# A change to a kernel

A Trainium2 kernel in Tile. Each change is traced through the code before it is run; then its result is given, and at the end why.

## The inputs

From the reference program:

~~~python
D_MODEL = 1024
BATCH = 1
SEQ = 256
DEPTH = 2
POOL_WIDTH = D_MODEL // 4
POOL_WINDOWS = (2, 4, 8, 16)
POOL_GROUPS = len(POOL_WINDOWS)
POOL_GROUP_DIM = POOL_WIDTH // POOL_GROUPS
CONV_WIDTH = D_MODEL // 4
CONV_K = 3
HEAD_DIM = 64
ATTN_HEADS = 8
ATTN_WIDTH = ATTN_HEADS * HEAD_DIM
ROPE_DIM = HEAD_DIM // 4
ROPE_THETA = 500000.0
MOBA_BLOCK = 256
MOBA_TOPK = 3
Q_CHUNK = 32
N_BRANCH = 3
IN_WIDTH = POOL_WIDTH + 3 * CONV_WIDTH + 3 * ATTN_WIDTH + N_BRANCH * D_MODEL
D_FF = -(-8 * D_MODEL // (3 * 256)) * 256
EPS = 1e-6
NEG = -1e30
POS_OFFSET_MAX = 1024
CHUNK = 64
Q_BLOCK = 128
MLA_HEADS = 8
DIFF_HEADS = 4
FOX_HEADS = 4
D_MIX = (MLA_HEADS + DIFF_HEADS + FOX_HEADS) * HEAD_DIM
MLA_Q_RANK = 384
MLA_KV_RANK = 256
MLA_NOPE = 64
MLA_ROPE = 32
MLA_V = HEAD_DIM
DIFF_QK = HEAD_DIM // 2
DIFF_V = HEAD_DIM
DIFF_ROT = DIFF_QK // 4
DIFF_W = DIFF_HEADS * HEAD_DIM
FOX_W = FOX_HEADS * HEAD_DIM
N_EXPERTS = 16
N_GROUPS = 4
GROUP_SIZE = N_EXPERTS // N_GROUPS
def setup_inputs(seed=0):
    out = dict(first_inputs(seed))
    for name, value in second_inputs(seed + 1).items():
        if name != "x":
            out[name + "_2"] = value
    return out
def setup_inputs(seed=0):
    import zlib
    import numpy as np
    out = dict(_drawn_inputs(seed))
    spreads = {}
    factors = {'q_norm_w': 4.896,
     'k_norm_w': 3.933,
     'mla_q_norm_g_2': 8.0,
     'mla_kv_norm_g_2': 6.269,
     'diff_lam_q1_2': 3.51,
     'diff_lam_k1_2': 6.007,
     'diff_subln_g_2': 2.831}
    for name, (base, spread) in spreads.items():
        noise = np.random.default_rng([zlib.crc32(name.encode()), seed]).standard_normal(out[name].shape)
        drawn = base * np.exp(spread * noise) if base else spread * noise
        out[name] = jnp.asarray(drawn.astype(out[name].dtype))
    for name, factor in factors.items():
        out[name] = (out[name] * factor).astype(out[name].dtype)
    return out
~~~

## The kernel

This version passes the check below. Parts that the changes do not touch are left out, as marked.

~~~python
import math
from contextlib import ExitStack
from itertools import chain
import numpy as np
import concourse.bass as bass
import concourse.tile as tile
from concourse import mybir
from concourse._compat import with_exitstack
F32 = mybir.dt.float32
F32R = mybir.dt.float32r
BF16 = mybir.dt.bfloat16
I32 = mybir.dt.int32
AF = mybir.ActivationFunctionType
OP = mybir.AluOpType
AX = mybir.AxisListType
PSUM = bass.MemoryType.PSUM
P = 128
T = 256
D = 1024
KD = D // P
L = 2
EPS = 1e-6
LN_EPS = 1e-5
ALPHA = (2 * L) ** 0.25
D_FF = 2816
NFF = D_FF // P
IN_W = 5632
IN2_W = 2212
N_EXP = 16
D_EXP = 512
SLOTS = 64
NPAIR = N_EXP // 2
CW = {}
# ... lines 34 to 38 left out
CONST_W = _o
CONST_KEEP = CW["causal"][0]
def const_array():
    c = np.zeros((P, CONST_W), np.float32)
    def put(name, v):
        o, w = CW[name]
        c[:, o:o + w] = v
# ... lines 46 to 64 left out
def kernel_body(ctx: ExitStack, tc: tile.TileContext, A, const, out):
    nc = tc.nc
    V, S, G, PE = nc.vector, nc.scalar, nc.gpsimd, nc.tensor
    ctx.enter_context(tc.manual_schedule(engines={mybir.EngineType.PE}))
    cst = ctx.enter_context(tc.tile_pool(name="cst", bufs=1))
    units = ctx.enter_context(tc.tile_pool(name="units", bufs=1))
    tmp = ctx.enter_context(tc.tile_pool(name="tmp", bufs=6))
    sml = ctx.enter_context(tc.tile_pool(name="sml", bufs=5))
    pmm = ctx.enter_context(tc.tile_pool(name="pmm", bufs=4, space=PSUM))
    pat = ctx.enter_context(tc.tile_pool(name="pat", bufs=4, space=PSUM))
    cnt = [0]
    def nm(s):
        cnt[0] += 1
        return f"{s}_{cnt[0]}"
    def t512(dt=F32):
        return tmp.tile([P, 512], dt, tag="t", name=nm("t"))
    def small(w):
        return sml.tile([P, w], F32, tag=f"s{w}", name=nm("s"))
    def mm_bank():
        return pmm.tile([P, 512], F32, tag="mm", name=nm("mm"))
    def at_bank():
        return pat.tile([P, 512], F32, tag="at", name=nm("at"))
    steps, posts = [], []
    def pump(n=1):
        while posts:
            posts.pop(0)()
        while n and steps:
            if next(steps[0], False) is False:
                steps.pop(0)
            else:
                n -= 1
    def behind(ins, gen):
        while True:
            with tc.issue_after(ins.ins):
                more = next(gen, False)
            if more is False:
                return
            yield
    def later(post):
        post()
        yield
    def finish():
        while posts or steps:
            pump()
    side = []
    def pace(*insts):
        while side:
            with ExitStack() as es:
                for inst in insts:
                    es.enter_context(tc.issue_after(inst.ins))
                if next(side[0], False) is not False:
                    return
            side.pop(0)
    def in_turn(*gens):
        gens = list(gens)
        while gens:
            for g in list(gens):
                if next(g, False) is False:
                    gens.remove(g)
                else:
                    yield
    def together(*gens):
        gens = list(gens)
        while gens:
            gens = [g for g in gens if next(g, False) is not False]
            if gens:
                yield
    U_STATE, U_NAT, U_HL, U_YHL, U_SPLIT, U_PROB = 0, 14, (1, 2), (3, 4), (5, 6, 7), (15, 16)
    RING_START = (17, 18, 19, 20, 21, 15, 16, 3, 4, 8, 10, 17, 18, 19, 20, 21)
    RING_ATT = (17, 18, 19, 20, 21)
    RING_FF = (17, 18, 19, 20, 21, 15, 16)
    U_ADA, U_ADA_FF = (11, 13), (3, 4)
    RING_MIX = (17, 18, 19, 20, 21)
    RING_MOE = (8, 10, 11, 0, 12, 13, 9, 17, 18, 19, 20, 21, 5, 6, 7, 3, 4)
    UNIT = {8: 2560}
    def unit(u, name, dt=F32):
        return units.tile([P, UNIT.get(u, 2048)], dt, tag=f"u{u}", name=nm(name))
    def carve(t):
        o = [0]
        def take(*shape):
            n = int(np.prod(shape))
            a = t[:, o[0]:o[0] + n]
            o[0] += n
            assert o[0] <= t.shape[1], (o[0], t.shape)
            if len(shape) == 2:
                a = a.rearrange("p (a b) -> p a b", a=shape[0])
            elif len(shape) == 3:
                a = a.rearrange("p (a b c) -> p a b c", a=shape[0], b=shape[1])
            return a
        return take
    class HL:
        def __init__(self, us, name):
            self.t = [unit(u, name, F32R).rearrange("p (k n) -> p k n", n=512)[:, 0:4] for u in us]
        def __getitem__(self, k):
            return self.t[k // 4][:, k % 4]
    ring = {"units": RING_ATT, "at": 0}
    ahead = {}
    def use_ring(us):
        ring["units"], ring["at"] = us, 0
    def oldest(us):
        n = ring["at"] % len(ring["units"])
        old = [u for u in ring["units"][n:] + ring["units"][:n] if u in us]
        return tuple(u for u in us if u not in old) + tuple(dict.fromkeys(old))
    def slot(name="raw"):
        u = ring["units"][ring["at"] % len(ring["units"])]
        ring["at"] += 1
        return unit(u, name)
    def raw(src, k, n, keep=False):
        key = (src.tensor.name, src.offset, str(src.ap))
        if key in ahead:
            return ahead.pop(key)
        v = slot()[:, :k * n].rearrange("p (k n) -> p k n", k=k)
        nc.sync.dma_start(v, src)
        if keep:
            ahead[key] = v
        return v
    def wview(w, l, r0, r1, c0, c1):
        return w[l, r0:r1, c0:c1].rearrange("(k p) n -> p k n", p=P)
    def k_chunks(w, l, K, c0, c1, keep=False):
        step = max(1, 2048 // (c1 - c0))
        return [(k0, raw(wview(w, l, k0 * P, min(K, k0 + step) * P, c0, c1), min(step, K - k0), c1 - c0, keep))
                for k0 in range(0, K, step)]
    def c_chunk(w, l, r0, r1, c):
        return raw(wview(w, l, r0, r1, c, c + 256), (r1 - r0) // P, 256)
    nsplit = [0]
    splits = list(U_SPLIT)
    def more_splits(us):
        n = nsplit[0] % len(splits)
        splits[:] = us + splits[n:] + splits[:n]
        nsplit[0] = 0
    def fewer_splits(us):
        n = nsplit[0] % len(splits)
        splits[:] = [u for u in splits[n:] + splits[:n] if u not in us]
        nsplit[0] = 0
    early, held = {}, []
    def split_early(src):
        early[src.tensor.name, src.offset, str(src.ap)] = split(src)
    def split(src):
        key = (src.tensor.name, src.offset, str(src.ap))
        if key in early:
            return early.pop(key)
        k, n = src.shape[1], src.shape[2]
        u = unit(splits[nsplit[0] % len(splits)], "split", F32R)
        nsplit[0] += 1
        h = u[:, :k * n].rearrange("p (k n) -> p k n", k=k)
        lo = u[:, 1024:1024 + k * n].rearrange("p (k n) -> p k n", k=k)
        with ExitStack() as es:
            if held:
                for inst in held.pop():
                    es.enter_context(tc.issue_after(inst.ins))
            S.copy(h, src)
            V.tensor_sub(lo, src, h)
        return h, lo
    def ws_tile(rawv, m, x, k0=0, ps=None, first=True, last=True):
        K = rawv.shape[1]
        h, lo = split(rawv[:, :, m * P:(m + 1) * P])
        if ps is None:
            ps = mm_bank()
        for k in range(K):
            PE.matmul(ps, h[:, k], x[k0 + k], start=first and k == 0, stop=False)
            PE.matmul(ps[:, :T], lo[:, k], x[k0 + k][:, :T], start=False, stop=last and k == K - 1)
        return ps
    def ws_tiles(tiles, x):
        sp = [split(r[:, :, m * P:(m + 1) * P]) for r, m in tiles]
        pss = [mm_bank() for _ in tiles]
        K = tiles[0][0].shape[1]
        for k in range(K):
            for ps, (h, lo) in zip(pss, sp):
                PE.matmul(ps, h[:, k], x[k], start=k == 0, stop=False)
                PE.matmul(ps[:, :T], lo[:, k], x[k][:, :T], start=False, stop=k == K - 1)
        return pss
    def fold(ps, dst):
        b = t512()
        return S.copy(b[:, :T], ps[:, T:]), V.tensor_add(dst, ps[:, :T], b[:, :T])
    def xs_part(ps, chunks, x, n, K, pumps=0):
        step = max(1, 1024 // n)
        for kc, v in chunks:
            for k0 in range(0, v.shape[1], step):
                kk = min(step, v.shape[1] - k0)
                h, lo = split(v[:, k0:k0 + kk])
                for i in range(2):
                    for j in range(kk):
# ... lines 247 to 252 left out
                        PE.matmul(ps[i][:, :n], xl, h[:, j], start=False, stop=z)
                    pump((pumps + i) // 2)
    def xs_gemm(chunks, x, n, pumps=0):
        ps = [mm_bank(), mm_bank()]
        xs_part(ps, chunks, x, n, chunks[-1][0] + chunks[-1][1].shape[1], pumps)
        return ps
    def to_hl(dst, src):
        S.copy(dst[:, :T], src)
        V.tensor_sub(dst[:, T:], src, dst[:, :T])
    con = cst.tile([P, CONST_KEEP], F32, name="con")
# ... lines 263 to 265 left out
    def C(name):
        o, w = CW[name]
        return con[:, o:o + w]
    ident = C("ident")
    cols = cst.tile([P, 2 * P], F32, name="cols")
    COL = {}
    row = [0]
    def stage_rows(eng, name, ap, n):
        r, m = row[0], ap.shape[0]
        for l in range(m // n):
            COL[f"{name}{l}"] = r + l * n
        eng.dma_start(stage[r // P][r % P:r % P + m, :], ap)
        row[0] = r + m
    def rows(ap):
        return ap.rearrange("l (k p) -> (l k) p", p=P)
# ... lines 281 to 288 left out
    posi = cst.tile([P, 2, 2], I32, name="posi")
# ... lines 290 to 292 left out
    def first_weights(k0):
        return [raw(wview(A["w_in"], 0, k0 * P, (k0 + 4) * P, 1024 + 512 * j, 1536 + 512 * j), 4, 512) for j in range(3)]
# ... lines 295 to 300 left out
    rbias = cst.tile([P, N_EXP], F32, name="rbias")
    fbias = cst.tile([P, L, 4], F32, name="fbias")
    rw = cst.tile([P, KD, N_EXP], F32, name="rw")
# ... lines 304 to 319 left out
    LN_NAMES = ["ln_in"] + [f"ln{j}_{l}" for j in (1, 2) for l in range(L)]
    NLR = 4 * len(LN_NAMES)
    LN_ROW = {}
# ... lines 323 to 346 left out
    pb = at_bank()
# ... lines 348 to 351 left out
    cs = cst.tile([P, KD], F32, name="cs")
    V.tensor_scalar_mul(cs, cact, 0.5)
    def mask_of(name):
        o = CW[name][0] - CONST_KEEP
        return masks[:, o:o + P]
    identb = cst.tile([P, P], BF16, name="identb")
    V.tensor_copy(identb, ident)
    causalb = cst.tile([P, P], BF16, name="causalb")
    V.tensor_copy(causalb, mask_of("causal"))
    chunkb = cst.tile([P, P], BF16, name="chunkb")
    V.tensor_copy(chunkb, mask_of("chunk"))
    beforeb = cst.tile([P, P], BF16, name="beforeb")
    V.tensor_copy(beforeb, mask_of("before"))
    ones = cst.tile([P, P], F32, name="ones")
    V.memset(ones, 1.0)
    onesb = cst.tile([P, P], BF16, name="onesb")
    V.memset(onesb, 1.0)
    epst = cst.tile([P, 3], F32, name="epst")
# ... lines 370 to 374 left out
        pb = at_bank()
# ... lines 376 to 379 left out
    def columns(i):
        pb = at_bank()
        PE.transpose(pb[:, :P], stage[i], ident)
        V.tensor_copy(cols[:, i * P:(i + 1) * P], pb[:, :P])
    columns(0)
    def col(name, i=0):
        return cols[:, COL[name] + i:COL[name] + i + 1]
    def colr(name, a, b):
        return cols[:, COL[name] + a:COL[name] + b]
    MAGIC_RSQRT = float(0x5f3759df - 2 ** 31)
    def rstd_small(dst, ms, scale, eps, w):
        v, t, y = small(w), small(w), small(w)
        ii = sml.tile([P, w], I32, tag=f"i{w}", name=nm("ii"))
        yi = sml.tile([P, w], I32, tag=f"i{w}", name=nm("yi"))
        V.tensor_scalar(v, ms, scale, eps, op0=OP.mult, op1=OP.add)
        V.tensor_scalar(ii, v.bitcast(I32), 1, None, op0=OP.logical_shift_right)
# ... lines 396 to 404 left out
    def warm(func, dep):
        S.activation(small(2)[:, 0:1], dep, func, scale=0.0, bias=epst[:, 1:2])
    def rstd_wide(ps, n):
        t = t512()
        y, z = t[:, :T], t[:, T:]
        S.activation(y, ps[:, :T], AF.Abs_reciprocal_sqrt, scale=1.0 / n, bias=epst[:, 0:1])
        V.scalar_tensor_tensor(z, ps[:, :T], n * EPS, y, op0=OP.add, op1=OP.mult)
        V.scalar_tensor_tensor(z, z, -0.5 / n, y, op0=OP.mult, op1=OP.mult)
        V.scalar_tensor_tensor(y, z, 1.5, y, op0=OP.add, op1=OP.mult)
        return y
# ... lines 415 to 429 left out
    def soft(ps, nh, scale, pt):
        mx, ng, sm, rs = small(4), small(4), small(4), small(4)
        V.reduce_max(mx[:, :nh], ps, axis=AX.X)
        V.tensor_scalar_mul(ng[:, :nh], mx[:, :nh], -scale)
        for h_ in range(nh):
            last_exp[0] = S.activation(pt[:, h_], ps[:, h_], AF.Exp, bias=ng[:, h_:h_ + 1], scale=scale, accum_out=sm[:, h_:h_ + 1])
        V.reciprocal(rs[:, :nh], sm[:, :nh])
        return rs
    def probs(sets, maskb, i, scale):
        n = P if i == 0 else T
        nh = len(sets[0][0])
        vs = [at_bank()[:, :nh * n].rearrange("p (h t) -> p h t", h=nh) for _ in sets]
        for a in range(nh):
            for v, (lhs, rhs, _) in zip(vs, sets):
                PE.matmul(v[:, a], lhs[a][:, i * P:(i + 1) * P], rhs[a][:, :n], start=True, stop=False)
            for v in vs:
                PE.matmul(v[:, a, n - P:], identb, maskb, start=False, stop=True)
        return [soft(v, nh, scale, pt) for v, (_, _, pt) in zip(vs, sets)]
    nprob = [0]
    def prob_unit():
        nprob[0] += 1
        return prob_views(unit(U_PROB[(nprob[0] - 1) % 2], "prob"))
    def prob_views(u):
        return u[:, 0:512].rearrange("p (h t) -> p h t", h=4), u[:, 512:1536].rearrange("p (h t) -> p h t", h=4)
    def attend(sets, ps, maskb, scale, E):
        rs = probs([(lhs, rhs, p[0]) for (lhs, rhs), p in zip(sets, ps)], maskb, 0, scale)
        for (p0, _), r in zip(ps, rs):
# ... lines 457 to 467 left out
        def product(heads, pts, evict):
            po = at_bank()
            for h, (v, _, _) in enumerate(heads):
                PE.matmul(po[64 * h:64 * h + 64, :T], v[:, 0], pts[h][:, :T], start=True, stop=False)
            for h, (v, _, _) in enumerate(heads):
                PE.matmul(po[64 * h:64 * h + 64, P:T], v[:, 1], pts[h][:, T:T + P], start=False, stop=True)
            evict(po)
# ... lines 475 to 491 left out
    NF = 28
    rsin = cst.tile([P, 2, NF], F32, name="rsin")
    rcos = cst.tile([P, 2, NF], F32, name="rcos")
# ... lines 495 to 515 left out
    lamt = cst.tile([P, L], F32, name="lamt")
    subc = cst.tile([P, L], F32, name="subc")
    rwg = cst.tile([P, L, KD, N_EXP], F32, name="rwg")
    rwb = cst.tile([P, L, N_EXP], F32, name="rwb")
    rws = cst.tile([P, L, N_EXP], F32, name="rws")
    lnrow = cst.tile([64, 512], F32R, name="lnrow")
    lnsel = cst.tile([64, NLR], F32R, name="lnsel")
# ... lines 523 to 547 left out
    mod = cst.tile([P, L, 48], F32, name="mod")
    def ada_out(l, j, ps):
        m = t512()[:, :P]
        V.tensor_copy(m, ps[:, :P])
        def post():
            PE.transpose(ps[:, P:T], m, ident)
            V.tensor_add(mod[:, l, 4 * j:4 * j + 4], ps[:, P:T:32], colr(f"b_ada{l}", 4 * j, 4 * j + 4))
        posts.append(post)
    def ada_pe(l, j, ch):
        ps = at_bank()
        for k0, r in ch:
            for k in range(k0, k0 + r.shape[1]):
                for q in range(4):
                    PE.matmul(ps[32 * q:32 * q + 32, :P], cs[:, k:k + 1].to_broadcast([P, 32]), r[:, k - k0, q * P:(q + 1) * P], start=k == 0, stop=k == KD - 1)
        ada_out(l, j, ps)
    def ada_side(l, us, jobs, gp=False):
        loads = {}
        def load(n, h_):
            if n < len(jobs):
                j = jobs[n][0]
                v = unit(us[h_], "ada").rearrange("p (k n) -> p k n", k=4)
                nc.gpsimd.dma_start(v, wview(A["w_ada"], l, 512 * h_, 512 * h_ + 512, 512 * j, 512 * j + 512))
                loads[n, h_] = v
# ... lines 571 to 597 left out
    def ada_end(l, j, acc):
        ps = at_bank()
        for q in range(4):
            PE.matmul(ps[32 * q:32 * q + 32, :P], ones[:, 0:32], acc[:, q * P:(q + 1) * P], start=True, stop=True)
        ada_out(l, j, ps)
    def modc(l, which, k):
        return mod[:, l, 8 * which + k:8 * which + k + 1]
    scw = cst.tile([P, 2 * L, KD], F32, name="scw")
    def norm_scale(acc=None):
        ps = at_bank()
        if acc is not None:
            PE.matmul(ps[:, :T], ones, acc, start=True, stop=False)
        for k in range(KD) if acc is None else (KD - 2, KD - 1):
            sq = t512()
            S.activation(sq[:, :T], xT[:, k], AF.Square)
            PE.matmul(ps[:, :T], ones, sq[:, :T], start=k == 0, stop=k == KD - 1)
        return rstd_wide(ps, D)
    def modulate(hl, l, which, wname, y, ks):
        sc_i, sh_i = (1, 0) if which == 0 else (4, 3)
        sw = scw[:, 2 * l + which]
        a, b = ks[0], ks[-1] + 1
        V.scalar_tensor_tensor(sw[:, a:b], mod[:, l, 8 * sc_i + a:8 * sc_i + b], 1.0, colr(f"{wname}{l}", a, b), op0=OP.add, op1=OP.mult)
        for k in ks:
            u = t512()
            sh = modc(l, sh_i, k)
            V.scalar_tensor_tensor(u[:, :T], xT[:, k], sw[:, k:k + 1], y, op0=OP.mult, op1=OP.mult)
            S.activation(hl[k][:, :T], u[:, :T], AF.Identity, bias=sh)
            V.scalar_tensor_tensor(hl[k][:, T:], u[:, :T], sh, hl[k][:, :T], op0=OP.add, op1=OP.subtract)
    def norm_T(l, which, wname, acc, fill):
        chunks = [k_chunks(A["w_ada"], l, KD, 512 * j, 512 * j + 512) for j in fill]
        need = 2 if which else 1
        ada_pe(l, fill[0], chunks[0])
        while len(posts) > 1:
            posts.pop(0)()
        y = norm_scale(acc)
        for j, ch in zip(fill[1:], chunks[1:]):
            ada_pe(l, j, ch)
            posts.pop(0)()
            need -= 1
            if need == 0:
                hl = HL(U_HL, "hl")
                modulate(hl, l, which, wname, y, range(KD))
        steps.append(later(posts.pop(0)))
        return hl
    st = [None]
    bs = [None]
    def stats(q, i=None, src=None, new=True, n=2):
        w = D // n
        if q == 0 and not i and new:
            bs[0] = small(64)[:, :12 * n].rearrange("p (i c) -> p i c", i=2)
        for i in range(2) if i is None else (i,):
            V.bn_stats(bs[0][:, i, 6 * q:6 * q + 6], src[i] if src else st[0][:, i, w * q:w * q + w])
    last_mv = [None]
    def norm_params():
        mv = last_mv[0] = small(4).rearrange("p (a b) -> p a b", a=2)
        for i in range(2):
            V.bn_aggr(mv[:, i], bs[0][:, i])
        y, h, z, rs, nb = small(2), small(2), small(2), small(2), small(2)
        S.activation(y, mv[:, :, 1], AF.Abs_reciprocal_sqrt, bias=epst[:, 2:3])
        V.tensor_scalar(h, mv[:, :, 1], LN_EPS, -0.5, op0=OP.add, op1=OP.mult)
        for i in range(2):
            V.scalar_tensor_tensor(z[:, i:i + 1], y[:, i:i + 1], h[:, i:i + 1], y[:, i:i + 1], op0=OP.mult, op1=OP.mult)
        V.scalar_tensor_tensor(rs, z, 1.5, y, op0=OP.add, op1=OP.mult)
        V.scalar_tensor_tensor(nb, mv[:, :, 0], -1.0, rs, op0=OP.mult, op1=OP.mult)
        return rs, nb
    def normalise(rs, nb, src=None):
        t = st[0]
        for q in range(2):
            sl = slice(512 * q, 512 * q + 512)
            a, b = (src[0], src[1]) if src and q else (t[:, 0, sl], t[:, 1, sl])
            last = (S.activation(t[:, 0, sl], a, AF.Identity, bias=nb[:, 0:1], scale=rs[:, 0:1]),
                    V.tensor_scalar(t[:, 1, sl], b, rs[:, 1:2], nb[:, 1:2], op0=OP.mult, op1=OP.add))
        return last
    def gain_bank(lname, v, q, pb=None):
        pb = pb or at_bank()
        r_ = LN_ROW[lname, v] + q
        PE.matmul(pb, lnsel[:, r_:r_ + 1].to_broadcast([64, P]), lnrow, start=True, stop=True)
        return pb
    def gains(lname, banks=()):
        t = st[0]
        if banks:
            banks = [gain_bank(lname, v, 0, b) for v, b in enumerate(banks)]
            yield
        for q in range(2):
            g_, b_ = banks if banks and q == 0 else [gain_bank(lname, v, q) for v in range(2)]
            for i in range(2):
                s_ = t[:, i, 512 * q:512 * q + 512]
                V.scalar_tensor_tensor(s_, s_, ALPHA, g_, op0=OP.mult, op1=OP.mult)
                V.scalar_tensor_tensor(s_, b_, ALPHA, s_, op0=OP.mult, op1=OP.add)
            yield
    def transposed(evict, qs=range(4)):
        for q in qs:
            pb = at_bank()
            for j in range(2):
                for i in range(2):
                    PE.transpose(pb[:, j * T + i * P:j * T + (i + 1) * P], st[0][:, i, (2 * q + j) * P:(2 * q + j + 1) * P], ident)
            evict(q, pb)
    def natural(q):
# ... lines 696 to 699 left out
        for i in range(2):
            pb = at_bank()
            for j in range(4):
                PE.transpose(pb[:, j * P:(j + 1) * P], xT[:, 4 * q + j, i * P:(i + 1) * P], ident)
# ... lines 704 to 711 left out
    def block1(l, acc):
        W = A["w_in"]
# ... lines 714 to 725 left out
        def normed(j, ps):
            ss = small(16)
            for i in range(2):
                sq = t512()
                S.activation(sq, ps[i], AF.Square)
                V.reduce_sum(ss[:, 8 * i:8 * i + 8], sq.rearrange("p (h d) -> p h d", h=8), axis=AX.X)
            rs = small(16)
            rstd_small(rs, ss, 1.0 / 64, EPS, 16)
            for i in range(2):
                V.tensor_mul(qkn[j][:, i], ps[i].rearrange("p (h d) -> p h d", h=8),
                             rs[:, 8 * i:8 * i + 8, None].to_broadcast([P, 8, 64]))
                G.tensor_mul(qkn[j][:, i], qkn[j][:, i], qkw[:, j, None, :].to_broadcast([P, 8, 64]))
            rope(qkn[j], rcos[:, :, 0:8], rsin[:, :, 0:8], 8)
        if l == 0:
            hl = HL(U_HL, "hl")
            ada_pe(0, 0, ada_first[0])
            ada_pe(0, 2, ada_first[2])
            pump()
            w_first.append(first_weights(4))
            use_ring(RING_ATT[3:] + RING_ATT[:3])
            modulate(hl, 0, 0, "norm1_w", acc, range(4))
            pss = [[mm_bank(), mm_bank()], [mm_bank(), mm_bank()], None]
            for j in range(3):
                if j == 2:
                    pss[2] = [at_bank(), at_bank()]
                xs_part(pss[j], [(0, w_first[0][j])], hl, 512, KD, 1)
                if j < 2:
                    ada_pe(0, 1 + 2 * j, ada_first[1 + 2 * j])
            modulate(hl, 0, 0, "norm1_w", acc, range(4, 8))
            for j in range(3):
                xs_part(pss[j], [(4, w_first[1][j])], hl, 512, KD)
                if j < 2:
                    normed(j, pss[j])
            ps = pss[2]
        else:
            use_ring(oldest(RING_FF) + (3, 4) + 40 * RING_ATT)
# ... lines 762 to 774 left out
        def attention():
            for j in range(2):
                for pr in range(0, 4, 2):
                    pb = at_bank()
                    for a in range(2):
                        for i in range(2):
# ... lines 781 to 788 left out
            def evict(a):
                return lambda po: to_hl(yhl[4 + a], po[:, :T])
# ... lines 791 to 803 left out
        for c in range(4):
            r = c_chunk(W, l, 0, D, 256 * c)
            for m in range(2):
# ... lines 807 to 811 left out
                else:
                    done = fold(ps, (up[:, m, 16:], cu[:, m], bc[:, m])[c])
                pump(((2, 1, 1, 1), (0, 2, 0, 2))[l == 0][2 * c + m] if c < 2 else 1)
                if c == 3:
                    pace(*done)
            if l == 0 and c == 2:
                columns(1)
        def pool_conv():
            pooled = cu
            for m in range(2):
# ... lines 822 to 825 left out
                    nx = t512()
                    lo = 2 * w - 1
                    G.tensor_add(nx[:, lo:272], cur[:, lo:272], cur[:, lo - w:272 - w])
                    res.append(nx)
                    cur = nx
                    w *= 2
                u = up[:, m, 16:]
                head = small(16)
                for hh in range(2):
                    sl = slice(64 * hh, 64 * hh + 64)
                    src = res[(0 if m == 0 else 2) + hh]
                    V.scalar_tensor_tensor(pooled[sl, m], src[sl, 16:272], C("invw")[sl, m:m + 1], u[sl, :], op0=OP.mult, op1=OP.subtract)
                    V.tensor_mul(head[sl], src[sl, 16:32], C("invc")[sl, 16 * m:16 * m + 16])
                    V.tensor_sub(pooled[sl, m, 0:16], head[sl], u[sl, 0:16])
                yield
            for m in range(2):
                pb = at_bank()
                PE.matmul(pb[:, :T], pwt[:, m], pooled[:, m], start=True, stop=True)
                yp = col(f"pool_scale{l}", m)
                S.activation(yhl[m][:, :T], pb[:, :T], AF.Copy, scale=yp)
                V.scalar_tensor_tensor(yhl[m][:, T:], pb[:, :T], yp, yhl[m][:, :T], op0=OP.mult, op1=OP.subtract)
                cw = [col(f"conv_w{l}", 2 * j + m) for j in range(3)]
                a_ = t512()
                S.activation(a_[:, :T], zz[:, m, 0:T], AF.Copy, scale=cw[0])
                V.scalar_tensor_tensor(a_[:, :T], zz[:, m, 1:T + 1], cw[1], a_[:, :T], op0=OP.mult, op1=OP.add)
                yield
                V.scalar_tensor_tensor(a_[:, :T], zz[:, m, 2:T + 2], cw[2], a_[:, :T], op0=OP.mult, op1=OP.add)
                G.tensor_mul(a_[:, :T], a_[:, :T], bc[:, m])
                S.copy(yhl[2 + m][:, :T], a_[:, :T])
                G.tensor_sub(yhl[2 + m][:, T:], a_[:, :T], yhl[2 + m][:, :T])
                yield
        steps.append(pool_conv())
        for j in range(12):
            r = c_chunk(W, l, 0, D, 2560 + 256 * j)
            for m in range(2):
# ... lines 861 to 864 left out
                S.activation(gates[mm // 8][:, mm % 8], f[:, :T], AF.Tanh, scale=0.5)
                pump()
                pace(*done)
            if j == 3:
                finish()
                acc_g = carve(unit(12, "acc"))
                side[:] = [together(*side, ada_side(l, U_PROB, [(8, acc_g(512), 1), (9, acc_g(512), 2)], True))]
            if l == 0 and j == 4:
                params = load_parameters(carve(unit(14, "par")))
# ... lines 874 to 876 left out
        for m in range(KD):
# ... lines 878 to 893 left out
            E = G if m < KD - 2 else V
            E.tensor_add(t0[:, :T], t0[:, :T], t0[:, T:])
            E.tensor_add(t0[:, :T], t0[:, :T], t1[:, :T])
            done = (S.activation(mhl[m][:, :T], t0[:, :T], AF.Copy, scale=0.5),
                    V.scalar_tensor_tensor(mhl[m][:, T:], t0[:, :T], 0.5, mhl[m][:, :T], op0=OP.mult, op1=OP.subtract))
            pump()
            pace(*done)
        while side:
            pace()
        finish()
        sqs = acc_g(T)
        def residual(ps, gi, m, squares=True):
            gc = modc(l, gi, m)
            b = t512()
# ... lines 908 to 922 left out
        for j in range(4):
            r = wo[j] if j < 2 else c_chunk(A["w_out"], l, 0, D, 256 * j)
            for m in range(2):
                residual(early_.pop(0) if early_ else ws_tile(r, m, mhl), 2, 2 * j + m)
        fewer_splits([11, 13])
        wg = [c_chunk(A[w_], l, 0, D, 0) for w_ in ("w_gate", "w_up")]
# ... lines 929 to 935 left out
        for j in range(11):
            rg, ru = wg if j == 0 else [c_chunk(A[w_], l, 0, D, 256 * j) for w_ in ("w_gate", "w_up")]
            early_ = ws_tiles(first, h2) if j == 0 else None
            for m in range(2):
# ... lines 940 to 949 left out
                V.scalar_tensor_tensor(ahl[k][:, T:], u_[:, :T], 0.5, ahl[k][:, :T], op0=OP.mult, op1=OP.subtract)
                pump()
                pace(*done)
        fewer_splits([14])
# ... lines 954 to 957 left out
        for j in range(4):
            banks = [mm_bank() for _ in range(2)]
            for q, (k0, k1) in enumerate(((0, 8), (8, 16), (16, 22))):
                r = c_chunk(A["w_down"], l, k0 * P, k1 * P, 256 * j)
                for m in range(2):
                    ws_tile(r, m, ahl, k0=k0, ps=banks[m], first=q == 0, last=q == 2)
                    pump()
                    pace(*done)
            for m in range(2):
                done = residual(banks[m], 5, 2 * j + m, l + 1 < L)
            if l == L - 1 and j % 2:
                steps.append(natural(j // 2))
        while side:
            pace()
        while steps:
            pump()
        return sqs
    rotary_tables()
# ... lines 976 to 978 left out
    def mixer_first(l):
        use_ring(oldest(RING_MIX)[:2])
        return k_chunks(A["w_in_2"], l, KD, 0, 384, keep=True)
    def mixer_ahead(l):
        use_ring(tuple(u for u in RING_MIX if u not in ring["units"]) + ring["units"])
        k_chunks(A["w_in_2"], l, KD, 384, 672, keep=True)
        k_chunks(A["mla_w_uq_2"], l, 3, 0, 384, keep=True)
    def hidden_T(l):
        hT = unit(U_PROB[1], "hT").rearrange("p (k t) -> p k t", k=KD)
        lg = [mm_bank(), mm_bank()]
        def ev(q, pb):
            S.copy(hT[:, 2 * q:2 * q + 2].rearrange("p k t -> p (k t)"), pb)
        def logits(ks):
            for k in ks:
                for i in range(2):
                    PE.matmul(lg[i][:, 0:N_EXP], hT[:, k, i * P:(i + 1) * P], rwg[:, l, k], start=k == 0, stop=k == KD - 1)
# ... lines 995 to 1000 left out
    def mixer(l):
        W = A["w_in_2"]
        gn = "ln_in" if l == 0 else "ln2"
        hl = HL(U_HL, "hl")
        def ev(q, pb):
            for j in range(2):
                k = 2 * q + j
                src = pb[:, j * T:(j + 1) * T]
                g_, b_ = col(f"{gn}_g0", k), col(f"{gn}_b0", k)
                S.activation(hl[k][:, :T], src, AF.Identity, scale=g_, bias=b_)
                u = t512()
                V.tensor_scalar(u[:, :T], src, g_, b_, op0=OP.mult, op1=OP.add)
                (G if j else V).tensor_sub(hl[k][:, T:], u[:, :T], hl[k][:, :T])
# ... lines 1014 to 1023 left out
        QK = [carve(unit(u, "QK")) for u in (12, 13)]
        QT, KT = [], []
# ... lines 1026 to 1030 left out
        def rank_in(ps, n, dst, kt, gname):
# ... lines 1032 to 1044 left out
            rs = sml.tile([P, 2], F32, tag="rank", name=nm("rank"))
            rstd_small(rs, ss, 1.0 / w, EPS, 2)
            def turn():
                for k in range(kt):
                    pb = at_bank()
                    for i in range(2):
                        PE.transpose(pb[:, i * P:(i + 1) * P], nat[i][:, k * P:(k + 1) * P], ident)
                    g_ = col(f"{gname}{l}", k)
                    S.activation(dst[k][:, :T], pb[:, :T], AF.Copy, scale=g_)
                    V.scalar_tensor_tensor(dst[k][:, T:], pb[:, :T], g_, dst[k][:, :T], op0=OP.mult, op1=OP.subtract)
                    yield
# ... lines 1056 to 1073 left out
        def key_rotary():
            pk = at_bank()
            for i in range(2):
                PE.matmul(pk[64:96, i * P:(i + 1) * P], krn[:, i], ident, start=True, stop=True)
            for g in range(2):
                V.tensor_copy(KT[g][64:96], pk[64:96, None, :T].to_broadcast([32, 4, T]))
            yield
        def mla_turn(g):
            for a in range(0, 4, 2):
                for d_, w_, src in ((QT[g], 96, lambda i, h_: qv[:, i, h_]), (KT[g], 64, lambda i, h_: kvv[:, i, h_, 0:64])):
                    pb = at_bank()
                    for b in range(2):
                        for i in range(2):
                            o = b * T + i * P
                            PE.transpose(pb[:w_, o:o + P], src(i, 4 * g + a + b), ident)
                    (S.copy if w_ == 96 else V.tensor_copy)(d_[:w_, a:a + 2].rearrange("p a t -> p (a t)"), pb[:w_])
                    yield
        def mla_probs(g, box):
            box.append(prob_unit())
            yield from attend([([QT[g][:96, a] for a in range(4)], [KT[g][:96, a] for a in range(4)])], box, chunkb, 96 ** -0.5, (V, V))
        def mla_out(g, box):
            def evict(pr):
                return lambda po: to_hl(ohl[2 * g + pr], po[:, :T])
            p0, p1 = box[0]
            yield from pv_T([([(kvv[:, :, 4 * g + a, 64:128], p0[:, a], p1[:, a]) for a in (2 * pr, 2 * pr + 1)], evict(pr))
                             for pr in range(2)])
        dqT, dkT = QT[0][:, 0:2], KT[0][:, 0:2]
        pd, last_prob = {}, []
        def diff_turn():
            for d_, o_ in ((dqT, 0), (dkT, 256)):
                pb = at_bank()
                for b in range(2):
                    for i in range(2):
                        PE.transpose(pb[:, b * T + i * P:b * T + (i + 1) * P], dqk[:, i, o_ + b * P:o_ + (b + 1) * P], ident)
                V.tensor_copy(d_.rearrange("p a t -> p (a t)"), pb)
                yield
# ... lines 1110 to 1126 left out
        def diff_out():
            got = []
            def evict(po):
                o = t512()
                S.copy(o[:, :T], po[:, :T])
                S.activation(o[:, T:], po[:, :T], AF.Square)
                got.append(o)
            def scaled(pr):
                pm = at_bank()
                PE.matmul(pm[:, :T], C("blk"), got[pr][:, T:], start=True, stop=True)
                y = rstd_wide(pm, 64)
                o_ = got[pr]
                V.scalar_tensor_tensor(o_[:, :T], o_[:, :T], subc[:, l:l + 1], y, op0=OP.mult, op1=OP.mult)
                to_hl(ohl[4 + pr], o_[:, :T])
# ... lines 1141 to 1166 left out
        def decay_sums(lf):
            pc = at_bank()
            PE.matmul(pc[:, 0:4], C("upto"), lf[:, 0], start=True, stop=True)
            PE.matmul(pc[:, 4:8], ones, lf[:, 0], start=True, stop=False)
            PE.matmul(pc[:, 4:8], C("upto"), lf[:, 1], start=False, stop=True)
            pcv = pc[:, 0:8].rearrange("p (a h) -> p a h", a=2)
            V.tensor_scalar_mul(faq[:, :, :, 64], pcv, 8.0)
            V.tensor_scalar_mul(fak[:, :, :, 65], pcv, -8.0)
            yield
        def fox_turn():
            for a in range(0, 4, 2):
                for d_, s_ in ((QT[1], faq), (KT[1], fak)):
                    pb = at_bank()
                    for b in range(2):
                        for i in range(2):
                            PE.transpose(pb[:66, b * T + i * P:b * T + (i + 1) * P], s_[:, i, a + b], ident)
                    (V.tensor_copy if d_ is KT[1] else S.copy)(d_[:66, a:a + 2].rearrange("p a t -> p (a t)"), pb[:66])
                    yield
        def fox_probs(box):
            box.append(prob_views(unit(10, "prob")))
            yield from attend([([QT[1][:66, a] for a in range(4)], [KT[1][:66, a] for a in range(4)])], box, causalb, 0.125, (V, V))
        def fox_out(box):
            def evict(pr):
                return lambda po: to_hl(ohl[6 + pr], po[:, :T])
            p0, p1 = box[0]
            yield from pv_T([([(fv[:, :, 64 * a:64 * a + 64], p0[:, a], p1[:, a]) for a in (2 * pr, 2 * pr + 1)], evict(pr))
                             for pr in range(2)])
# ... lines 1194 to 1217 left out
        def out(k2, j, pumps=0):
            v = wo[k2 // 2][j][1]
            xs_part(po[j], [(2 * k2, v[:, 2 * (k2 % 2):2 * (k2 % 2) + 2])], ohl, 512, KD, pumps)
        def add_out(j):
            for i in range(2):
                t = st[0][:, i, 512 * j:512 * j + 512]
                last = V.tensor_add(t, t, po[j][i])
            with tc.issue_after(last.ins):
                stats(j)
# ... lines 1227 to 1244 left out
    def moe(l, turn):
        use_ring(RING_MOE + (U_PROB[0],) + 12 * RING_MOE)
        lg = next(turn)
        hn = [unit(u, "hn", F32R).rearrange("p (a d) -> p a d", a=2) for u in U_HL]
        y = st[0]
        def r3(dt=F32):
            return small(32).rearrange("p (a e) -> p a e", a=2)
        rs, nb = norm_params()
        warm(AF.Tanh, rs[:, 0:1])
        sc, bi, c1 = r3(), r3(), r3()
        for i in range(2):
            V.scalar_tensor_tensor(c1[:, i], rws[:, l], nb[:, i:i + 1], rwb[:, l], op0=OP.mult, op1=OP.add)
        for i in range(2):
            V.scalar_tensor_tensor(sc[:, i], lg[i][:, 0:N_EXP], rs[:, i:i + 1], c1[:, i], op0=OP.mult, op1=OP.add)
        done = S.activation(sc, sc, AF.Tanh, scale=0.5)
        V.tensor_scalar(sc, sc, 1.0, 0.5, op0=OP.add, op1=OP.mult)
        V.tensor_add(bi, sc, rbias[:, None, :].to_broadcast([P, 2, N_EXP]))
        with tc.issue_after(done.ins):
            for q in range(2):
                sl = slice(512 * q, 512 * q + 512)
                for i in range(2):
                    S.activation(y[:, i, sl], y[:, i, sl], AF.Identity, bias=nb[:, i:i + 1], scale=rs[:, i:i + 1])
                for i in range(2):
                    S.copy(hn[0][:, i, sl], y[:, i, sl])
                    if q == 0:
                        G.tensor_sub(hn[1][:, i, sl], y[:, i, sl], hn[0][:, i, sl])
        b4 = bi.rearrange("p a (g j) -> p (a g) j", g=4)
        pairs = small(64)[:, :48].rearrange("p (g j) -> p g j", j=6)
        V.tensor_add(pairs[:, :, 0:3], b4[:, :, 0:3], b4[:, :, 1:4])
        V.tensor_add(pairs[:, :, 3:5], b4[:, :, 0:2], b4[:, :, 2:4])
        V.tensor_add(pairs[:, :, 5:6], b4[:, :, 0:1], b4[:, :, 3:4])
        gs, key, ing, mx = [small(8).rearrange("p (a g) -> p a g", a=2) for _ in range(4)]
        v = t512().rearrange("p (c g k j) -> p c g k j", c=4, g=8, k=4)
        other, own = b4[:, :, None, :].to_broadcast([P, 8, 4, 4]), b4[:, :, :, None].to_broadcast([P, 8, 4, 4])
        earlier = C("earlier")[:, None, :].to_broadcast([P, 8, 16])
        k3 = lambda c: v[:, c].rearrange("p g k j -> p g (k j)")
        rank = r3().rearrange("p a (g j) -> p (a g) j", g=4)
        V.reduce_max(gs.rearrange("p a g -> p (a g)"), pairs, axis=AX.X)
        V.tensor_tensor(v[:, 0], other, own, op=OP.is_gt)
        V.reduce_max(mx[:, :, 0], gs, axis=AX.X)
        V.tensor_tensor(v[:, 1], other, own, op=OP.is_equal)
        for i in range(2):
            V.scalar_tensor_tensor(key[:, i], gs[:, i], mx[:, i, 0:1], C("gkey"), op0=OP.is_ge, op1=OP.mult)
        V.tensor_mul(k3(1), k3(1), earlier)
        V.reduce_max(mx[:, :, 1], key, axis=AX.X)
        V.tensor_add(k3(0), k3(0), k3(1))
        V.tensor_tensor(ing, key, mx[:, :, 1:2].to_broadcast([P, 2, 4]), op=OP.is_equal)
        V.reduce_sum(rank, v[:, 0], axis=AX.X)
        ing4 = ing.rearrange("p a g -> p (a g)")[:, :, None].to_broadcast([P, 8, 4])
        mb = sml.tile([P, 2, N_EXP], BF16, tag="mb", name=nm("mb"), bufs=1)
        mask = sml.tile([P, 2, N_EXP], F32, tag="mask", name=nm("mask"), bufs=1)
        for m_ in (mb, mask):
            V.scalar_tensor_tensor(m_.rearrange("p a (g j) -> p (a g) j", g=4), rank, 1.5, ing4, op0=OP.is_lt, op1=OP.mult)
        gained = gains(f"ln1_{l}", [mm_bank(), mm_bank()])
        next(gained)
        pp = at_bank()
        PE.matmul(pp[:, 0:16], beforeb, mb[:, 0], start=True, stop=True)
        PE.matmul(pp[:, 16:32], onesb, mb[:, 0], start=True, stop=False)
        PE.matmul(pp[:, 16:32], beforeb, mb[:, 1], start=False, stop=True)
        PE.matmul(pp[:, 32:48], onesb, mb[:, 0], start=True, stop=False)
        PE.matmul(pp[:, 32:48], onesb, mb[:, 1], start=False, stop=True)
        pos = sml.tile([P, 2, N_EXP], F32, tag="pos", name=nm("pos"), bufs=1)
        V.scalar_tensor_tensor(pos, pp[:, 0:32].rearrange("p (a e) -> p a e", a=2), 1.0, mask, op0=OP.add, op1=OP.mult)
        def one_hot(g, pos):
            oh = sml.tile([P, 2, 4 * SLOTS], F32R, tag="oh", name=nm("oh"), bufs=2)
            for i in range(2):
                V.tensor_tensor(oh[:, i].rearrange("p (e s) -> p e s", e=4),
                                pos[:, i, 4 * g:4 * g + 4, None].to_broadcast([P, 4, SLOTS]),
                                C("count")[:, None, :].to_broadcast([P, 4, SLOTS]), op=OP.is_equal)
            return oh
        def gather(g, oh):
            xg = unit(U_PROB[(g + 1) % 2], "xg").rearrange("p (k s) -> p k s", k=KD)
            return xg, gather_steps(xg, oh)
        def gather_steps(xg, oh):
            for k in range(KD):
                ps = at_bank()
                n = 0
                for q in range(2):
                    for i in range(2):
                        PE.matmul(ps[:, :4 * SLOTS], hn[q][:, i, k * P:(k + 1) * P], oh[:, i], start=n == 0, stop=n == 3)
                        n += 1
                S.activation(xg[:, k], ps[:, :4 * SLOTS], AF.Identity, scale=col(f"ln1_g{l}", k), bias=col(f"ln1_b{l}", k))
                yield
        oh = one_hot(0, pos)
        for i in range(2):
            last = V.tensor_sub(hn[1][:, i, 512:], y[:, i, 512:], hn[0][:, i, 512:])
        xg, more = gather(0, oh)
        for _ in range(2):
            next(more)
        with tc.issue_after(last.ins):
            gate = sml.tile([P, 2, N_EXP], F32, tag="gate", name=nm("gate"), bufs=1)
            V.tensor_mul(gate, sc, mask)
            den = small(4)
            V.reduce_sum(den[:, 0:2], gate, axis=AX.X)
            V.reciprocal(den[:, 2:4], den[:, 0:2])
            V.tensor_mul(gate, gate, den[:, 2:4, None].to_broadcast([P, 2, N_EXP]))
            mx = small(4)
            V.reduce_max(mx[:, 0:1], pp[:, 32:48], axis=AX.X)
            V.tensor_scalar(mx[:, 1:4], C("count")[:, 0:3], 64.0, 0.5, op0=OP.mult, op1=OP.add)
            V.tensor_tensor(mx[:, 1:4], mx[:, 0:1].to_broadcast([P, 3]), mx[:, 1:4], op=OP.is_gt)
            V.reduce_sum(mx[:, 0:1], mx[:, 1:4], axis=AX.X)
            nri = sml.tile([P, 1], I32, tag="nri", name=nm("nri"), bufs=1)
            V.tensor_scalar_add(nri, mx[:, 0:1], 1.0)
            pos2 = sml.tile([P, 2, N_EXP], F32, tag="pos2", name=nm("pos2"), bufs=1)
            V.tensor_copy(pos2, pos)
        steps.append(behind(last, gained))
        def proj(ps, lhs, ws, nk, mid=None, more=()):
            for k in range(nk):
                if mid and k == 1:
                    mid()
                for b in range(2):
                    PE.matmul(ps[64 * b:64 * b + 64, :], lhs(k, b), ws[k][b], start=k == 0, stop=k == nk - 1)
                if k % 2:
                    for _ in range(2):
                        next(iter(more), None)
        def combine_T(p, oh):
            go = t512()
            o = (p % 2) * P
            for i in range(2):
                V.tensor_tensor(go[:, i * P:(i + 1) * P].rearrange("p (e s) -> p e s", e=2),
                                oh.bitcast(F32)[:, i, o:o + P].rearrange("p (e s) -> p e s", e=2),
                                gate[:, i, 2 * p:2 * p + 2, None].to_broadcast([P, 2, SLOTS]), op=OP.mult)
            pb = at_bank()
            for i in range(2):
                PE.transpose(pb[:, i * P:(i + 1) * P], go[:, i * P:(i + 1) * P], ident)
            V.tensor_copy(go[:, T:], pb[:, :T])
            return go[:, T:]
        def pair(p, xg, more, oh, wg, wu, wd, done=None):
            def xs(k, b):
                o = ((2 * p + b) % 4) * SLOTS
                return xg[:, k, o:o + SLOTS]
# ... lines 1376 to 1379 left out
            if done:
                pump(2)
            proj(pu, xs, wu, KD)
            th, a = t512(), t512()
            S.activation(th, pg, AF.Tanh, scale=0.5)
            V.scalar_tensor_tensor(th, th, 1.0, pg, op0=OP.add, op1=OP.mult)
            V.scalar_tensor_tensor(a, th, 0.5, pu, op0=OP.mult, op1=OP.mult)
            pump()
            pb = at_bank()
            for j in range(4):
                PE.transpose(pb[:, j * P:(j + 1) * P], a[:, j * P:(j + 1) * P], ident)
            aT = t512()
            S.copy(aT, pb)
            if done:
                warm(AF.Abs_reciprocal_sqrt, aT[:, 0:1])
            pump()
            if not done:
                got = combine_T(p, oh)
            n = len(wd)
            w = D // n
            yos = []
            def combine():
                for q, yo in enumerate(yos):
                    for i in range(2):
                        pc = at_bank()
                        PE.matmul(pc[:, :w], got[:, i * P:(i + 1) * P], yo, start=True, stop=True)
                        ys = y[:, i, w * q:w * q + w]
                        V.tensor_add(ys, ys, pc[:, :w])
                        if done:
                            done(q, i, n=n)
                    yield
# ... lines 1411 to 1424 left out
            def piece(name, k0, nk, c0, nc_):
                v = slot()[:, :2 * nk * nc_].rearrange("p (b k n) -> p b k n", b=2, k=nk)
                for b in range(2):
                    nc.sync.dma_start(v[:, b], wview(A[name][l], 2 * p + b, k0 * P, (k0 + nk) * P, c0, c0 + nc_))
                return v
# ... lines 1430 to 1474 left out
    split_early(first[0][1][:, 0:2])
    normalise(*norm_params(), st.pop())
    for l in range(L):
        moe(l, mixer(l))
# ... lines 1479 to 1491 left out
    for q in range(2):
        sl = slice(512 * q, 512 * q + 512)
        for i in range(2):
            t = st[0][:, i, sl]
            if (q, i) == (0, 1):
                continue
# ... lines 1498 to 1501 left out
_INS = ['x', 'c', 'positions', 'norm1_w', 'norm2_w', 'w_ada', 'b_ada', 'w_in', 'pool_w', 'pool_scale', 'conv_w',
# ... lines 1503 to 1507 left out
def kernel(**inputs):
# ... lines 1509 to 1512 left out
    for name in _INS:
        a = np.ascontiguousarray(inputs[name])
        arrays[f"in_{name}_dram"] = a
        aps[name] = nc.dram_tensor(f"in_{name}_dram", a.shape, mybir.dt.from_np(a.dtype), kind="ExternalInput").ap()
    c = const_array()
    arrays["in_const_dram"] = c
    const = nc.dram_tensor("in_const_dram", c.shape, F32, kind="ExternalInput").ap()
    out = nc.dram_tensor("out_0_dram", (1, T, D), F32, kind="ExternalOutput").ap()
# ... lines 1521 to 1525 left out
~~~

## The check

Each version is built for the chip and then run in the instruction-level simulator with its race detector on. The run must end, and the outputs must be finite and agree with the reference within bounds. A version can fail by a data race, a semaphore race, a deadlock, NaN or inf, wrong values, a read of memory that it has not written, or a refusal by the build. The simulator fills memory that was never written with NaN and refuses most reads of bytes that still belong to an earlier tile. Tile gives a tile its slot at its first write; tiles of one tag take their slots in the order in which the code first writes them, while other ready work may be reordered; a deadlock over slots is found when the kernel is built. The race detector takes semaphore waits and drains, with what follows from them, as order. Queue order serves between TensorE's matmuls and transposes, except in the row-tile case below; on another engine it does not order a compute instruction's write after an earlier compute instruction's read, whatever the distance. It also counts as data races, when nothing orders them, two engines on one PSUM bank and 32-partition quadrant, reads included; two matmuls from different row tiles of one tiling mode into one bank and quadrant; and two Pool instructions in which different Q7 cores both read or both write the same 16 partitions, the cores being counted from each operand's start partition. A wait on an engine's compute instruction covers its earlier compute instructions. Most reads of SBUF or PSUM bytes last written under another tensor's name are refused, padding included.

## Change 1, to the kernel above

~~~diff
--- before.py
+++ after.py
@@ -85,9 +85,11 @@
     def at_bank():
         return pat.tile([P, 512], F32, tag="at", name=nm("at"))
     steps, posts = [], []
+    aged = [0]
     def pump(n=1):
-        while posts:
+        for _ in range(min(aged[0], len(posts))):
             posts.pop(0)()
+        aged[0] = len(posts)
         while n and steps:
             if next(steps[0], False) is False:
                 steps.pop(0)
@@ -106,6 +108,10 @@
     def finish():
         while posts or steps:
             pump()
+    def busy(n, w=512):
+        pb = at_bank()
+        for _ in range(n):
+            PE.matmul(pb[:, :w], onesb, onesb[:, None, :].to_broadcast([P, w // P, P]), start=True, stop=True)
     side = []
     def pace(*insts):
         while side:
@@ -743,6 +749,7 @@
             pump()
             w_first.append(first_weights(4))
             use_ring(RING_ATT[3:] + RING_ATT[:3])
+            busy(12)
             modulate(hl, 0, 0, "norm1_w", acc, range(4))
             pss = [[mm_bank(), mm_bank()], [mm_bank(), mm_bank()], None]
             for j in range(3):
@@ -838,6 +845,7 @@
                     V.tensor_mul(head[sl], src[sl, 16:32], C("invc")[sl, 16 * m:16 * m + 16])
                     V.tensor_sub(pooled[sl, m, 0:16], head[sl], u[sl, 0:16])
                 yield
+            yield
             for m in range(2):
                 pb = at_bank()
                 PE.matmul(pb[:, :T], pwt[:, m], pooled[:, m], start=True, stop=True)
@@ -1266,8 +1274,6 @@
                     S.activation(y[:, i, sl], y[:, i, sl], AF.Identity, bias=nb[:, i:i + 1], scale=rs[:, i:i + 1])
                 for i in range(2):
                     S.copy(hn[0][:, i, sl], y[:, i, sl])
-                    if q == 0:
-                        G.tensor_sub(hn[1][:, i, sl], y[:, i, sl], hn[0][:, i, sl])
         b4 = bi.rearrange("p a (g j) -> p (a g) j", g=4)
         pairs = small(64)[:, :48].rearrange("p (g j) -> p g j", j=6)
         V.tensor_add(pairs[:, :, 0:3], b4[:, :, 0:3], b4[:, :, 1:4])
@@ -1295,8 +1301,10 @@
         mask = sml.tile([P, 2, N_EXP], F32, tag="mask", name=nm("mask"), bufs=1)
         for m_ in (mb, mask):
             V.scalar_tensor_tensor(m_.rearrange("p a (g j) -> p (a g) j", g=4), rank, 1.5, ing4, op0=OP.is_lt, op1=OP.mult)
+        V.tensor_sub(hn[1][:, 0, 0:512], y[:, 0, 0:512], hn[0][:, 0, 0:512])
         gained = gains(f"ln1_{l}", [mm_bank(), mm_bank()])
         next(gained)
+        busy(12)
         pp = at_bank()
         PE.matmul(pp[:, 0:16], beforeb, mb[:, 0], start=True, stop=True)
         PE.matmul(pp[:, 16:32], onesb, mb[:, 0], start=True, stop=False)
@@ -1326,6 +1334,7 @@
                 S.activation(xg[:, k], ps[:, :4 * SLOTS], AF.Identity, scale=col(f"ln1_g{l}", k), bias=col(f"ln1_b{l}", k))
                 yield
         oh = one_hot(0, pos)
+        V.tensor_sub(hn[1][:, 1, 0:512], y[:, 1, 0:512], hn[0][:, 1, 0:512])
         for i in range(2):
             last = V.tensor_sub(hn[1][:, i, 512:], y[:, i, 512:], hn[0][:, i, 512:])
         xg, more = gather(0, oh)
~~~

### Trace

1. The diff, hunk by hunk.
   - `pump`: a new list `aged = [0]`. The old loop ran every post. The new one runs `min(aged[0], len(posts))` posts, then stores `aged[0] = len(posts)`.
   - `busy(n, w=512)`: takes one `at` bank and issues n matmuls of `onesb` by broadcast `onesb` into it.
   - `block1`, l == 0: `busy(12)` before `modulate(hl, 0, 0, "norm1_w", acc, range(4))`.
   - `pool_conv`: one more `yield` between its two loops.
   - `moe`: the two Pool subtractions into `hn[1][:, i, 0:512]` go.
   - `moe`: a Vector subtraction for i = 0 follows the masks, and `busy(12)` follows `next(gained)`.
   - `moe`: a Vector subtraction for i = 1 follows `one_hot(0, pos)`.

2. What a post does. `ada_out` copies `ps[:, :P]` to `m` and appends `post`. The post transposes `m` into `ps[:, P:T]` and writes `mod[:, l, 4 * j:4 * j + 4]`. That `V.tensor_add` in the post is the only printed write of `mod`. The tile comes from `mod = cst.tile([P, L, 48], F32, name="mod")` with no printed memset. Lines 571 to 597, the rest of `ada_side`, are left out; its end, `ada_end`, also goes through `ada_out`.

3. `pump` by hand at its first deciding call, in `block1(0, acc)`.
   - `ada_pe(0, 0, ada_first[0])` appends post 0, whose target is `mod[:, 0, 0:4]`.
   - `ada_pe(0, 2, ada_first[2])` appends post 2, whose target is `mod[:, 0, 8:12]`.
   - `pump()` follows. In the old text `while posts:` runs both.
   - In the new text the count is `min(aged[0], 2)`. The initial value is 0, and it changes only at the end of the post loop in a `pump`, where it takes the number of posts then pending.
   - With no posts pending earlier the count is 0. Neither post runs, and `aged[0]` becomes 2.

4. Could `aged[0]` be 2 already at that call? It would need an earlier `pump` that ended with two posts pending. Posts come from `ada_out` (and `norm_T`'s `later` only reuses one). The printed calls that reach it before that `pump()` in layer 0's branch are just the two `ada_pe` calls. Setup lines such as 714 to 725 and 976 to 978 are left out and cannot be read, but no printed line calls `ada_pe` before `block1(0)`. On the printed lines the count is 0.

5. Does anything run the posts between that `pump()` and `modulate`?
   - `first_weights(4)` issues loads through `raw`.
   - `use_ring` sets a list.
   - `busy(12)` takes a bank and issues matmuls.
   None of these touches `posts`. So `modulate` is traced with both posts still queued.

6. What `modulate` reads. With `which == 0`, `sc_i, sh_i = 1, 0`, a = 0 and b = 4.
   - `V.scalar_tensor_tensor(sw[:, a:b], mod[:, l, 8 * sc_i + a:8 * sc_i + b], ...)` reads `mod[:, 0, 8:12]`, which is post 2's target.
   - `sh = modc(l, sh_i, k)` for k = 0 to 3 reads `mod[:, 0, 0:4]`, which is post 0's target, as the bias of `S.activation(hl[k][:, :T], ...)`.
   Each is read before its write has been traced. Tile derives dependencies from the traced order, so the later `tensor_add` becomes a write after this read rather than its producer. It cannot be moved ahead to supply the values. These bytes have no write before the read.

7. When do the posts run? `xs_part(pss[0], ...)` with pumps = 1 calls `pump((1 + i) // 2)`, that is `pump(0)` at i = 0. There `aged[0]` is 2, so both posts are executed, after matmuls that take `hl[0]` from `modulate`. That is too late for the first four k. The second `modulate`, over `range(4, 8)`, reads columns 4:8 and 12:16. Post 1 is appended after j = 0's `xs_part` and post 3 after j = 1's, and the several pumps inside the next `xs_part` age and run each. That half is supplied.

8. Termination elsewhere. In `finish`, `while posts or steps: pump()` with one fresh post takes two trips: the first sets `aged[0]` to 1, the second pops it. `norm_T` pops posts itself, and `min` guards against a stale `aged[0]`. No endless loop arises, and layer 1's `norm_T` runs its posts before its `modulate`.

9. Is `busy` legal? `onesb` is a BF16 `[P, P]` tile set by `V.memset(onesb, 1.0)` before use. Stationary is 128 by 128 and moving is 4 x 128 = 512 columns. The output is 512 fp32 = 2048 bytes, one bank, as the Trainium skill's PSUM page bounds it. All twelve matmuls use `start=True` on the full array, so no row tiles differ and queue order serves. Nobody reads the bank. At the first use, banks of posts 0 and 2 plus this one are three of the four `at` slots, and posts 0 and 2 come before the `at_bank` pair of j = 2. No slot cycle is visible there.

10. The `pool_conv` yield. The generator is drained by `finish()` at j == 3 of the gate loop, and the readers of `yhl` come after that. The extra step only shifts it by one pump.

11. The moved subtractions. Does `y` change before them? `next(gained)` stops at the yield right after the two `gain_bank` matmuls, before any write of `s_`. `steps.append(behind(last, gained))` comes later, and no `pump` stands between. So `y[:, 0, 0:512]` and `y[:, 1, 0:512]` still hold the normalised values, and `hn[0]` was written by `S.copy`. Both pieces of `hn[1]` are traced before `gather(0, oh)` is advanced. The operands are SBUF, full-partition and equal in shape, so they start in one quadrant. This hunk closes.

12. Weighing. The one fault found is at the first `modulate`: on the printed lines it reads `mod[:, 0, 0:4]` and `mod[:, 0, 8:12]` with no prior write, on every schedule, because the postponement is decided in the traced program. The memory was never written, so the expected first sign is the refused or NaN-filled read itself, ahead of any NaN reaching the output. A less likely alternative is that the report names the NaN. The remaining hunks close. The forecast is a read of never-written memory.

Verdict before the run: it reads memory that it has not written, or goes out of bounds (chance of passing: 5 in 100).

### Result

The version read memory that it had not written, or went out of bounds.

~~~text
RuntimeError: Attempt to read data for sbuf tensor mod_177 (id: 47) accessed memory that's uninitialized
~~~

## Trying a fix

Steps 3, 5 and 6 found it: `mod_177` is `mod`, whose `[:, 0, 0:4]` and `[:, 0, 8:12]` the first `modulate` reads while posts 0 and 2 stay queued. The aged count in `pump` set it off. Both posts must be traced after `busy(12)` and before that `modulate`.

~~~diff
--- before.py
+++ after.py
@@ -751,4 +751,6 @@
             use_ring(RING_ATT[3:] + RING_ATT[:3])
             busy(12)
+            while posts:
+                posts.pop(0)()
             modulate(hl, 0, 0, "norm1_w", acc, range(4))
             pss = [[mm_bank(), mm_bank()], [mm_bank(), mm_bank()], None]
~~~

Both posts now write their columns of `mod` before `modulate` reads them, with `busy(12)` still ahead of their transposes. The stale `aged[0]` of 2 is bounded by `min` and becomes 0 at the next `pump`. Three `at` banks are live of four. The remaining risk is a later post, delayed by one `pump`, that reaches a reader or holds a bank too long around left-out lines. That is possible but less likely than a pass. Chance of passing: 82 in 100.

The patched version passed the check.

The run confirms that the patched version meets the check; it was not run on a chip. The patch cures the fault: both writes are traced before the first `modulate`. It keeps `busy(12)`, the aged queue elsewhere and the moved subtractions, and gives up only the ageing of these two posts. The forecast's risk of a later post near left-out lines was a guess, and it did not show. The run tested no other hunk alone. The try says that both posts must be traced after `busy(12)`; the fault needs them only before `modulate`, and their place after `busy(12)` is a choice that keeps its matmuls ahead of their transposes.

## Why change 1 failed

The deciding rule comes from the code and the message: a read traced before its producer gets no data from it, since the dependencies follow the traced order. In the earlier kernel, `while posts:` in `pump` emptied the queue at this call and so protected these reads. A chip would be harmed too: by the code, the first four `hl` blocks would be built from whatever bytes `mod` held. That is not run.

The trace in hindsight. Steps 3 to 6 decided it; step 4's zero leaned on unprinted setup lines, and the result agrees. Step 8 is false in part: "layer 1's `norm_T` runs its posts before its `modulate`". By the printed loop with `which == 0`, `fill[0]`'s post has run when `need` reaches 0, but `fill[1]`'s is still queued; whether it matters depends on the unprinted `fill`, and the order is the same as before the change. Step 10's claim that readers of `yhl` come after `finish()` rests on left-out lines. The patched version's pass shows that `busy`, the extra yield and the moved subtractions meet the check together. Step 12's alternative of a NaN report did not occur.

To carry over. When a change makes a queue of deferred writers drain later, list each call that relied on it being emptied at once, and check that every value read before the queue next drains, here `mod` in `modulate`, has its writer traced before the read.
